# A change to a kernel

A Trainium2 kernel in Tile. Each change is traced through the code before it is run; then its result is given, and at the end why.

## The inputs

From the reference program:

~~~python
D_MODEL = 1024
BATCH = 1
SEQ = 512
DEPTH = 1
CHUNK = 64
QBLK = 128
A_QBLK = CHUNK
HEAD_DIM = 64
A_HEADS = 8
A_DIM = A_HEADS * HEAD_DIM
IDX_HEADS = 8
IDX_DIM = 64
TOPK_MAX = 256
B_HEADS = 8
B_DIM = B_HEADS * HEAD_DIM
C_HEADS = 4
C_HEAD_DIM = 128
C_DIM = C_HEADS * C_HEAD_DIM
N_MEM = 256
N_BRANCH = 3
D_FF = ((8 * D_MODEL // 3 + 255) // 256) * 256
REL_BUCKETS = 32
REL_MAX_DIST = 128
EPS = 1e-6
SPLIT_SIZES = (A_DIM, A_DIM, A_DIM, IDX_HEADS * IDX_DIM, IDX_DIM, IDX_HEADS,
               B_DIM, B_DIM, B_DIM, C_DIM, N_BRANCH * D_MODEL)
N_IN = sum(SPLIT_SIZES)
kernel_name = 'hybrid_dsa_stickbreak_memory_block'
_drawn_inputs = setup_inputs
def setup_inputs(seed: int = 0) -> dict:
    key = jax.random.key(seed)
    ks = jax.random.split(key, 20)
    f32 = jnp.float32
    def w(k, shape, fan_in):
        return jax.random.normal(k, shape, f32) * fan_in ** -0.5
    def gain(k, shape):
        return 1.0 + 0.02 * jax.random.normal(k, shape, f32)
    return {
        'x': jax.random.normal(ks[0], (BATCH, SEQ, D_MODEL), f32),
        'mem': jax.random.normal(ks[1], (BATCH, N_MEM, D_MODEL), f32),
        'rel_bias': 0.5 * jax.random.normal(ks[2], (REL_BUCKETS, A_HEADS), f32),
        'g_mix_pre': gain(ks[3], (DEPTH, D_MODEL)),
        'w_in': w(ks[4], (DEPTH, D_MODEL, N_IN), D_MODEL),
        'b_gate': 0.02 * jax.random.normal(ks[5], (DEPTH, N_BRANCH * D_MODEL), f32),
        'g_mem': gain(ks[6], (DEPTH, D_MODEL)),
        'w_mem_kv': w(ks[7], (DEPTH, D_MODEL, 2 * C_DIM), D_MODEL),
        'w_up_a': w(ks[8], (DEPTH, A_DIM, D_MODEL), A_DIM),
        'w_up_b': w(ks[9], (DEPTH, B_DIM, D_MODEL), B_DIM),
        'w_up_c': w(ks[10], (DEPTH, C_DIM, D_MODEL), C_DIM),
        'w_out': w(ks[11], (DEPTH, D_MODEL, D_MODEL), D_MODEL),
        'g_mix_post': gain(ks[12], (DEPTH, D_MODEL)),
        'g_ffn_pre': gain(ks[13], (DEPTH, D_MODEL)),
        'w_ffn_in': w(ks[14], (DEPTH, D_MODEL, 2 * D_FF), D_MODEL),
        'w_ffn_out': w(ks[15], (DEPTH, D_FF, D_MODEL), D_FF),
        'g_ffn_post': gain(ks[16], (DEPTH, D_MODEL)),
    }
def setup_inputs(seed=0):
    import zlib
    import numpy as np
    out = dict(_drawn_inputs(seed))
    spreads = {}
    factors = {'b_gate': 8.0,
     'g_mem': 8.0,
     'g_mix_post': 3.506,
     'g_ffn_pre': 3.314,
     'g_ffn_post': 17.545,
     'rel_bias': 4.773}
    for name, (base, spread) in spreads.items():
        noise = np.random.default_rng([zlib.crc32(name.encode()), seed]).standard_normal(out[name].shape)
        drawn = base * np.exp(spread * noise) if base else spread * noise
        out[name] = __import__('jax').numpy.asarray(drawn.astype(out[name].dtype))
    for name, factor in factors.items():
        out[name] = (out[name] * factor).astype(out[name].dtype)
    return out
~~~

## The kernel

This version passes the check below.

~~~python
from contextlib import ExitStack
import numpy as np
import concourse.bacc as bacc
import concourse.bass as bass
import concourse.tile as tile
from concourse import mybir
from concourse.bass_utils import run_bass_kernel_spmd
from concourse.masks import make_identity
F32 = mybir.dt.float32
F32R = mybir.dt.float32r
AF = mybir.ActivationFunctionType
OP = mybir.AluOpType
AX = mybir.AxisListType
P = 128
T = 512
D = 1024
NK = D // P
NT = T // P
DFF = 2816
NF = DFF // P
M = 256
EPS = 1e-6
BIG = 1e30
TAKEN = -3.4e38
REL = 640
GA, GB = 2.05, 1.85
FS, FM, GC, FC, FA, FB, FT, FR = 0.7, 50, 1.8, 2.0, 1.00, 2.20, 14, 1.0
FW = 10, 15, 99
C_AQ, C_AK, C_AV, C_IQ, C_IK, C_BQ, C_BK, C_BV, C_CQ, C_G = (
    0, 512, 1024, 1536, 2048, 2120, 2632, 3144, 3656, 4168)
BUCKET_START = (0, 1, 2, 3, 4, 5, 6, 7, 8, 12, 16, 23, 32, 46, 64, 91)
def rel_onehot():
    rel = 127 - np.arange(REL)
    b = np.searchsorted(np.asarray(BUCKET_START), np.abs(rel), side="right") - 1
    b = b + np.where(rel > 0, 16, 0)
    return (np.arange(32)[:, None] == b[None, :]).astype(np.float32)
class Layer:
    def __init__(self, ctx, tc, a):
        self.tc, self.nc, self.a = tc, tc.nc, a
        self.queue, self.owed, self.nw, self.late = [], 0.0, 0, None
        self.ordered = ExitStack()
        pool = lambda name, **kw: ctx.enter_context(tc.tile_pool(name=name, bufs=1, **kw))
        self.pool = pool
        self.const = pool("const")
        self.sb = pool("sb")
        self.ps = pool("ps", space=bass.MemoryType.PSUM)
        self.dram = pool("dram", space=bass.MemoryType.DRAM)
    BUFS = dict(h=8, act=22, wraw=3, wh=2, wl=2, lraw=2, pt=3, fin=4)
    LATE = ("lraw", "fin")
    def big(self, tag, dt=F32R):
        pool = self.att if tag == "pt" else self.late if tag in self.LATE else self.sb
        return pool.tile([P, 1024], dt, name=tag, tag=tag, bufs=self.BUFS[tag])
    def bank(self):
        return self.ps.tile([P, 512], F32, name="bank", tag="bank", bufs=8)
    def col(self, name, n=1, bufs=8):
        return self.sb.tile([P, n], F32, name=name, tag=name, bufs=bufs)
    def split(self, hi, lo, src, eng=None):
        self.nc.scalar.copy(hi, src)
        (eng or self.nc.vector).tensor_tensor(lo, src, hi.bitcast(F32), op=OP.subtract)
    def split_gain(self, hi, lo, src, g):
        self.nc.scalar.activation(hi, src, AF.Copy, scale=g)
        self.nc.vector.scalar_tensor_tensor(lo, src, g, hi.bitcast(F32), op0=OP.mult, op1=OP.subtract)
    def passes(self, out, pairs, first, last, **kw):
        n = len(pairs)
        for i, (sh, sl, mh, ml) in enumerate(pairs):
            self.nc.tensor.matmul(out, lhsT=sh, rhs=mh, start=first and i == 0, stop=False, **kw)
            self.nc.tensor.matmul(out, lhsT=sh, rhs=ml, start=False, stop=False, **kw)
            self.nc.tensor.matmul(out, lhsT=sl, rhs=mh, start=False, stop=last and i == n - 1, **kw)
    def load(self, src, kc, c, tag=None):
        self.nw += 1
        tag = tag or ("lraw" if self.late and self.nw % 2 else "wraw")
        raw = self.big(tag, F32)[:, :kc * c]
        self.nc.sync.dma_start(raw.rearrange("p (k c) -> p k c", c=c), src.rearrange("(k p) c -> p k c", p=P))
        return raw, c
    def parts(self, raw, tags=None, eng=None):
        raw, c = raw
        if tags is None and self.late and self.nw % 2:
            t = self.wide()
            v = [t[:, i:i + raw.shape[1]] for i in (0, 1024)]
        else:
            v = [self.big(t)[:, :raw.shape[1]] for t in tags or ("wh", "wl")]
        self.split(*v, raw, eng)
        return [x.rearrange("p (k c) -> p k c", c=c) for x in v]
    def wide(self):
        return self.late.tile([P, 2048], F32R, name="w2", tag="w2", bufs=4)
    def weights(self, src, kc, c):
        return self.parts(self.load(src, kc, c))
    def fill(self, us):
        self.owed += us
        while self.owed > 0 and self.queue:
            try:
                self.owed -= next(self.queue[0])
            except StopIteration:
                self.queue.pop(0)
        if not self.queue:
            self.owed = 0.0
    def drain(self, *gens):
        while self.queue and (not gens or any(g in self.queue for g in gens)):
            self.fill(1.0)
    def mix(self, a, b, n=1):
        for us in b:
            yield us + sum(next(a, 0.0) for _ in range(n))
        yield from a
    def add(self, *gens):
        self.queue += gens
        return gens[-1]
    def feat_k(self, out, w, acts, k, kc=NK, n=T, t0=0, c0=0, c=P):
        wh, wl = w
        self.passes(out, [(wh[:, k, c0:c0 + c], wl[:, k, c0:c0 + c],
                           acts[k][0][:, t0:t0 + n], acts[k][1][:, t0:t0 + n])], k == 0, k == kc - 1)
    def feat(self, out, w, acts, kc=NK, n=T, **kw):
        for k in range(kc):
            self.feat_k(out, w, acts, k, kc, n, **kw)
            if k % 2:
                yield 1.28 * n / T
    def pair(self, tag, n=T):
        t = self.big(tag)
        return t[:, 0:n], t[:, n:2 * n]
    def evac_q(self, ps, n):
        slot = self.big("act")
        e, o = slot[:, 0:n], slot[:, n:2 * n]
        self.split(e[0:64], e[64:128], ps[0:64])
        self.split(o[64:128], o[0:64], ps[64:128])
        return e, o
    def evac_k(self, ps):
        e, o = self.big("act"), self.att.tile([P, 2 * T], F32R, name="ko", tag="ko", bufs=5)
        for x, a, b in ((e, slice(0, 64), slice(64, 128)), (o, slice(64, 128), slice(0, 64))):
            self.split(x[a, 0:T], x[a, T:2 * T], ps[a])
            self.nc.sync.dma_start(x[b].bitcast(F32), x[a].bitcast(F32))
        return e, o
    def head_logits(self, out, q, k, s, h, n):
        x, y = q[h % 2][:, s], k[h % 2]
        self.nc.tensor.matmul(out, lhsT=x, rhs=y[:, 0:n], start=True, stop=False)
        self.nc.tensor.matmul(out, lhsT=x, rhs=y[:, T:T + n], start=False, stop=True)
    def feat_tiles(self, w_src, acts, out, js, n=T, t0=0, evac=None):
        per = T // n
        for j in js:
            w = self.weights(w_src[:, j * P:(j + 1) * P], NK, P)
            ps = self.bank()
            yield from self.feat(ps[:, 0:n], w, acts, n=n, t0=t0)
            if evac is not None:
                out[j] = evac(ps)
                continue
            if j % per == 0:
                slot = self.big("act")
            o = (j % per) * 2 * n
            out[j] = slot[:, o:o + n], slot[:, o + n:o + 2 * n]
            self.split(*out[j], ps[:, 0:n])
    def tok_tiles(self, w_src, acts, toks, out, heads=0):
        pss = [self.bank() for _ in toks]
        for kk in range(NK // 2):
            wh, wl = self.weights(w_src[kk * 256:(kk + 1) * 256, :], 2, 512)
            for t, ps in zip(toks, pss):
                s = slice(t * P, (t + 1) * P)
                for k2 in range(2):
                    k = 2 * kk + k2
                    ah, al = acts[k]
                    st, sp = k == 0, k == NK - 1
                    self.nc.tensor.matmul(ps, lhsT=ah[:, s], rhs=wh[:, k2], start=st, stop=False)
                    self.nc.tensor.matmul(ps, lhsT=ah[:, s], rhs=wl[:, k2], start=False, stop=False)
                    self.nc.tensor.matmul(ps, lhsT=al[:, s], rhs=wh[:, k2], start=False, stop=sp)
                yield 1.28
        for t, ps in zip(toks, pss):
            if heads:
                out[t] = self.big("act")
                v = out[t].rearrange("p (h c d) -> p h c d", h=heads, c=2)
                self.split(v[:, :, 0, :], v[:, :, 1, :], ps.rearrange("p (h d) -> p h d", h=heads))
            else:
                out[t] = self.pair("act")
                self.split(*out[t], ps)
    def squares(self, halves, both=False, to=None):
        ss = self.col("ss", 2)
        for c, x in enumerate(halves):
            if to is None:
                junk = self.sb.tile([P, 512], F32, name="junk", tag="gate", bufs=2)
            else:
                junk = to[:, c * 512:(c + 1) * 512]
            if both and c:
                self.nc.vector.tensor_tensor_reduce(junk, x, x, 1.0 / D, 0.0, OP.mult, OP.add, ss[:, c:c + 1])
            else:
                self.nc.scalar.activation(junk, x, AF.Square, scale=D ** -0.5, accum_out=ss[:, c:c + 1])
        return ss
    def rstd(self, ss):
        return self.rstd2(self.rstd1(ss))
    def rstd1(self, ss):
        ms, r = self.col("ms"), self.col("rs")
        self.nc.vector.tensor_scalar(ms, ss[:, 0:1], ss[:, 1:2], EPS, op0=OP.add, op1=OP.add)
        self.nc.gpsimd.tensor_tensor(r, ms, self.mhalf, op=OP.pow)
        return ms, r
    def rstd2(self, msr):
        (ms, r), t = msr, self.col("rt")
        self.nc.vector.scalar_tensor_tensor(t, r, ms, r, op0=OP.mult, op1=OP.mult)
        self.nc.vector.scalar_tensor_tensor(r, t, -3.0, r, op0=OP.add, op1=OP.mult)
        return r
    def scaled(self, out, x, r, eng=None):
        (eng or self.nc.vector).tensor_scalar(out, x, r, -0.5, op0=OP.mult, op1=OP.mult)
    def run(self):
        w_in, w_kv = self.a["w_in"], self.a["w_mem_kv"]
        late = ExitStack()
        att = ExitStack()
        self.att = att.enter_context(self.tc.tile_pool(name="att", bufs=1))
        with self.tc.manual_schedule(engines={mybir.EngineType.PE}):
            self.setup()
            memT, mk, mv, cq = [], {}, {}, {}
            self.index_keys(cq)
            xs = [self.load_rows(self.a["mem"], t) for t in range(2)]
            for x in xs:
                self.norm_in(x)
            self.iq = {}
            iqs = lambda js: self.feat_tiles(w_in[:, C_IQ:C_IQ + 512], self.hT, self.iq, js, T - P, P,
                                             lambda ps: self.evac_q(ps[:, 0:T - P], T - P))
            cqs = lambda js: self.feat_tiles(w_in[:, C_CQ:C_CQ + 512], self.hT, cq, js)
            mks = lambda js: self.feat_tiles(w_kv[:, 0:512], memT, mk, js, n=M)
            mvs = self.tok_tiles(w_kv[:, 512:1024], memT, (0, 1), mv)
            memTs = self.mem_T(xs, memT)
            iq = self.add(iqs(range(4)))
            kv = self.add(cqs((1,)), self.mix(memTs, cqs((2,)), 2), mks(range(4)), cqs((3,)), mvs)
            self.drain(iq)
            self.scores()
            self.drain(kv)
            a, aq = self.qkv(C_AQ, C_AK, C_AV)
            self.branch_c(cq, mk, mv)
            self.acc = {}
            self.add(self.merge(2, self.outC, "w_up_c"))
            self.drain(aq)
            self.select()
            self.fill(FM)
            b, bq = self.qkv(C_BQ, C_BK, C_BV)
            self.branch_a(*a)
            self.drain(bq)
            self.add(self.merge(0, self.outA, "w_up_a"))
            self.outB = []
            self.add(self.merge(1, self.outB, "w_up_b"))
            self.branch_b(*b)
            self.drain()
            att.close()
            self.late = late.enter_context(self.tc.tile_pool(name="late", bufs=1))
            self.mix_out()
            self.ffn()
        late.close()
    def setup(self):
        nc, a = self.nc, self.a
        w_in = a["w_in"]
        x = [self.load_rows(a["x"], t) for t in range(2)]
        rows = [self.const.tile([n, P], F32, name=f"rows{n}") for n in (8, 40)]
        row = lambda name: a[name].rearrange("(r p) -> r p", p=P)
        nc.scalar.dma_start(rows[0], row("g_mix_pre"))
        w_ik = self.load(w_in[:, C_IK:C_IK + 72], NK, 72)
        x += [self.load_rows(a["x"], t) for t in range(2, NT)]
        w_cq = self.load(w_in[:, C_CQ:C_CQ + P], NK, P)
        self.ident = self.const.tile([P, P], F32, name="ident")
        make_identity(nc, self.ident)
        self.diag = self.const.tile([P, 512], F32, name="diag")
        nc.gpsimd.memset(self.diag[:, 0:384], 0.0)
        nc.gpsimd.tensor_copy(self.diag[:, 384:512], self.ident)
        self.mhalf = self.const.tile([P, 1], F32, name="mhalf")
        nc.gpsimd.memset(self.mhalf, -0.5)
        self.cols = self.const.tile([P, 48], F32, name="cols")
        with self.tc.manual_schedule(engines={mybir.EngineType.DVE, mybir.EngineType.Activation, mybir.EngineType.Pool}):
            self.first(x, rows[0], w_ik, w_cq)
        for i, name, n in ((0, "g_mem", 8), (8, "g_ffn_pre", 8), (16, "b_gate", 24)):
            nc.sync.dma_start(rows[1][i:i + n], row(name))
        ps = self.bank()
        nc.tensor.transpose(ps[:, 0:40], rows[1], self.ident[0:40, 0:40])
        nc.vector.tensor_copy(self.cols[:, 8:48], ps[:, 0:40])
        rb = self.const.tile([32, 8], F32, name="rb")
        nc.sync.dma_start(rb, a["rel_bias"])
        oh = self.big("act", F32)[0:32, 0:REL]
        nc.sync.dma_start(oh, a["onehot"])
        rt = self.big("act", F32)[0:8, 0:REL]
        for c0, n in ((0, 512), (512, 128)):
            ps = self.bank()
            nc.tensor.matmul(ps[0:8, 0:n], lhsT=rb, rhs=oh[:, c0:c0 + n], start=True, stop=True)
            nc.vector.tensor_scalar(rt[:, c0:c0 + n], ps[0:8, 0:n], 8.0, None, op0=OP.mult)
        self.rel = self.dram.tile([8, REL], F32, name="rel")
        nc.sync.dma_start(self.rel, rt)
    def load_rows(self, src, t, tag="act"):
        x = self.big(tag, F32)
        self.nc.sync.dma_start(x, src[t * P:(t + 1) * P, :])
        return x
    def norm_in(self, x):
        self.scaled(x, x, self.rstd(self.squares([x[:, 0:512], x[:, 512:1024]])))
    def transposed(self, xs, k, g, hi, lo):
        n = len(xs) * P
        ps = self.bank()
        for t, x in enumerate(xs):
            self.nc.tensor.transpose(ps[:, t * P:(t + 1) * P], x[:, k * P:(k + 1) * P], self.ident)
        self.split_gain(hi, lo, ps[:, 0:n], self.cols[:, g + k:g + k + 1])
    def first(self, x, row, w_ik, w_cq):
        nc = self.nc
        self.hT = [self.pair("h") for _ in range(NK)]
        self.first_ps = self.bank(), self.bank()
        half = [slice(0, 256), slice(256, 512)]
        ms, bank = {}, {}
        def squares(t):
            ms[t] = self.squares([x[t][:, 0:512], x[t][:, 512:1024]], both=True)
        def mean(t):
            ms[t] = self.rstd1(ms[t])
        def scale(t):
            self.scaled(x[t], x[t], self.rstd2(ms[t]), nc.gpsimd if t > 1 else None)
        def trans(t, ks=range(NK)):
            for k in ks:
                b = t // 2, k
                if b not in bank:
                    bank[b] = self.bank()
                c = (t % 2) * P
                nc.tensor.transpose(bank[b][:, c:c + P], x[t][:, k * P:(k + 1) * P], self.ident)
        def split(pr, k):
            hi, lo = self.hT[k]
            self.split_gain(hi[:, half[pr]], lo[:, half[pr]], bank[pr, k][:, 0:256], self.cols[:, k:k + 1])
        def product(pr, i, k, w):
            c = (72, P)[i]
            self.feat_k(self.first_ps[i][0:c, half[pr]], w, self.hT, k, n=256, t0=256 * pr, c=c)
        squares(0)
        mean(0)
        ps = self.bank()
        nc.tensor.transpose(ps[:, 0:8], row, self.ident[0:8, 0:8])
        nc.vector.tensor_copy(self.cols[:, 0:8], ps[:, 0:8])
        squares(1)
        mean(1)
        scale(0)
        trans(0, range(5))
        scale(1)
        trans(1, range(5))
        trans(0, range(5, NK))
        trans(1, range(5, NK))
        ik = self.parts(w_ik, ("act", "act"), nc.gpsimd)
        squares(2)
        mean(2)
        split(0, 0)
        squares(3)
        split(0, 1)
        mean(3)
        scale(2)
        split(0, 2)
        split(0, 3)
        scale(3)
        split(0, 4)
        split(0, 5)
        cq = self.parts(w_cq, ("act", "act"), nc.gpsimd)
        split(0, 6)
        split(0, 7)
        for k in range(NK):
            product(0, 0, k, ik)
            if k > 3:
                trans(2, (k - 4,))
        for k in range(4):
            trans(3, (k,))
            split(1, k)
        for k in range(4, NK):
            trans(2, (k,))
            trans(3, (k,))
            split(1, k)
            product(0, 1, k - 4, cq)
        for k in range(4, NK):
            product(0, 1, k, cq)
        for i, w in enumerate((ik, cq)):
            for k in range(NK):
                product(1, i, k, w)
    def mem_T(self, xs, out):
        for k in range(NK):
            if k % 2 == 0:
                slot = self.big("act")
            o = (k % 2) * 512
            hi, lo = slot[:, o:o + M], slot[:, o + M:o + 2 * M]
            self.transposed(xs, k, 8, hi, lo)
            out.append((hi, lo))
            yield 0.25
    def index_keys(self, cq):
        nc = self.nc
        ps, ps0 = self.first_ps
        ik = self.big("act")
        kh, kl = ik[:, 0:T], ik[:, T:2 * T]
        self.ik = ik, ik
        self.split(kh[0:64], kl[0:64], ps[0:64])
        self.iwT = self.sb.tile([P, T], F32, name="iwT", tag="gate", bufs=2)
        nc.vector.tensor_copy(self.iwT[64:72], ps[64:72])
        nc.sync.dma_start(ik[64:128, :].bitcast(F32), ik[0:64, :].bitcast(F32))
        cq[0] = self.pair("act")
        self.split(*cq[0], ps0)
    def scores(self):
        nc, iq = self.nc, self.iq
        iw = self.const.tile([P, NT, 8], F32, name="iw")
        pt = self.bank()
        for i in range(NT):
            nc.tensor.transpose(pt[:, 8 * i:8 * i + 8], self.iwT[64:72, i * P:(i + 1) * P],
                                self.ident[64:72, 64:72])
        nc.vector.tensor_scalar(iw.rearrange("p i h -> p (i h)"), pt[:, 0:32], 8.0 ** -0.5, None, op0=OP.mult)
        self.score = [None]
        for i in range(1, NT):
            n = P * (i + 1)
            acc = self.const.tile([P, n], F32, name=f"score{i}")
            for h in range(8):
                q = slice((i - 1) * P, i * P)
                ps = self.bank()
                self.head_logits(ps[:, 0:n], iq[h // 2], self.ik, q, h, n)
                s = self.sb.tile([P, 512], F32, name="relu", tag="gate", bufs=2)
                nc.scalar.activation(s[:, 0:n], ps[:, 0:n], AF.Relu, scale=0.125)
                wcol = iw[:, i, h:h + 1]
                if h == 0:
                    nc.vector.tensor_scalar(acc, s[:, 0:n], wcol, None, op0=OP.mult)
                else:
                    nc.vector.scalar_tensor_tensor(acc, s[:, 0:n], wcol, acc, op0=OP.mult, op1=OP.add)
                self.fill(FS)
            self.score.append(acc)
    def select(self):
        nc = self.nc
        m0 = self.const.tile([P, P], F32, name="score0")
        nc.gpsimd.memset(m0, 0.0)
        nc.gpsimd.memset(m0[0:64, 64:128], -BIG)
        self.mask = [m0]
        for i in range(1, NT):
            n = P * (i + 1)
            s = self.score[i]
            nc.vector.memset(s[0:64, n - 64:n], -BIG)
            for _ in range(16):
                m8 = self.col("m8", 8, 2)
                nc.vector.max(m8, s)
                nc.vector.match_replace(out=s, in_to_replace=m8, in_values=s, imm_value=TAKEN)
            nc.vector.tensor_scalar(s, s, -3.39e38, -BIG, op0=OP.is_gt, op1=OP.mult)
            self.mask.append(s)
    def qkv(self, cq, ck, cv):
        w_in = self.a["w_in"]
        q, k, v = {}, {}, {}
        w = [w_in[:, c:c + 512] for c in (cq, ck, cv)]
        last = self.add(*(self.tok_tiles(w[2], self.hT, t, v, 8) for t in ((0, 1), (2, 3))),
                        *(self.feat_tiles(s, self.hT, o, (j,), evac=f) for j in range(4)
                          for s, o, f in ((w[0], q, lambda ps: self.evac_q(ps, T)), (w[1], k, self.evac_k))))
        return (q, k, v), last
    def logits(self, q, k, h, i):
        n = P * (i + 1)
        ps = self.bank()
        self.head_logits(ps[:, 0:n], q[h // 2], k[h // 2], slice(i * P, (i + 1) * P), h, n)
        return ps[:, 0:n]
    BANK = [(0, 0), (1, 0), (2, 0), (1, 384)]
    def values_T(self, p, b, pT):
        ps = self.bank()
        for j in ((0,), (1, 3), (2,))[b]:
            o = self.BANK[j][1]
            for i in range(j, NT):
                c = o + (i - j) * P
                self.nc.tensor.transpose(ps[:, c:c + P], p[i][:, j * P:(j + 1) * P], self.ident)
        w = (512, 512, 256)[b]
        hi, lo = self.pair("pt")
        self.split(hi[:, 0:w], lo[:, 0:w], ps[:, 0:w])
        pT.append((hi, lo))
    def values(self, pT, v, h, out):
        nc = self.nc
        ps = self.bank()
        for j in range(NT):
            b, o = self.BANK[j]
            n = (NT - j) * P
            w = v[j][:, h * P:(h + 1) * P]
            for i, part in enumerate(pT[b]):
                nc.tensor.matmul(ps[:, j * P:T], lhsT=w, rhs=part[:, o:o + n],
                                 start=j == 0 and i == 0, stop=j == NT - 1 and i == 1)
        t = self.att.tile([P, T], F32, name="vlow", tag="vlow", bufs=1)
        nc.scalar.copy(t[0:64], ps[64:128])
        if h % 2 == 0:
            self.vsum = self.att.tile([P, T], F32, name="vsum", tag="vsum", bufs=1)
        r = slice(64 * (h % 2), 64 * (h % 2) + 64)
        nc.vector.tensor_tensor(self.vsum[r], ps[0:64], t[0:64], op=OP.add)
        if h % 2:
            out.append(self.pair("act"))
            self.split(*out[h // 2], self.vsum)
    def heads(self, prob, v, out, gap, first):
        p, pT = {}, {}
        for s in range(9):
            if s < 8:
                p[s] = []
            if s:
                pT[s - 1] = []
            for i in range(NT):
                if s < 8:
                    p[s].append(prob(s, i))
                if s and i < 3:
                    self.values_T(p[s - 1], i, pT[s - 1])
                if s and i == 3:
                    self.values(pT[s - 1], v, s - 1, out)
                self.fill(gap)
            if s == 0:
                self.fill(first)
    def ptile(self, kind, i, extra=0):
        return self.att.tile([P, P * (i + 1) + extra], F32, name=f"{kind}{i}", tag=f"{kind}{i}",
                             bufs=2 if kind == "p" else 1)
    def branch_a(self, q, k, v):
        nc = self.nc
        self.outA = []
        toep = {}
        def prob(h, i):
            if i == 0:
                m = self.att.tile([P, T], F32, name="toep", tag="toep", bufs=1)
                src = self.rel[h:h + 1, 0:T]
                nc.sync.dma_start(m, bass.AP(tensor=src.tensor, offset=src.offset, ap=[[1, P], [1, T]]))
                toep[0] = m
            n = P * (i + 1)
            s = self.ptile("p", i)
            nc.gpsimd.tensor_tensor(s, toep[0][:, 0:n][:, ::-1], self.mask[i], op=OP.add)
            lg = self.logits(q, k, h, i)
            mn, sm, rc = self.col("mn"), self.col("sm"), self.col("rc")
            nc.vector.tensor_tensor_reduce(s, lg, s, -0.125, 3e38, OP.add, OP.min, mn)
            nc.scalar.activation(s, s, AF.Exp, bias=mn, scale=-1.0, accum_out=sm)
            nc.vector.reciprocal(rc, sm)
            nc.vector.tensor_scalar(s, s, rc, None, op0=OP.mult)
            return s
        self.heads(prob, v, self.outA, GA, FA)
    def branch_b(self, q, k, v):
        nc = self.nc
        def prob(h, i):
            n = P * (i + 1)
            lg = self.logits(q, k, h, i)
            e = self.ptile("e", i, 1)
            be = self.ptile("p", i)
            nc.gpsimd.memset(e[:, n:n + 1], 0.0)
            nc.scalar.activation(e[:, 0:n], lg, AF.Sigmoid, scale=-0.125)
            nc.scalar.activation(be, lg, AF.Sigmoid, scale=0.125)
            dg = self.diag[:, 512 - n:512]
            nc.vector.tensor_tensor_scan(e[:, 0:n][:, ::-1], e[:, 0:n][:, ::-1], dg[:, ::-1], 0.0,
                                         op0=OP.mult, op1=OP.add)
            nc.gpsimd.tensor_tensor(be, be, e[:, 1:n + 1], op=OP.mult)
            return be
        self.heads(prob, v, self.outB, GB, FB)
    def branch_c(self, cq, mk, mv):
        nc = self.nc
        sc = float(P) ** -0.5
        self.outC = []
        p = {}
        def prob(h, i):
            qh, ql = cq[h]
            s = slice(i * P, (i + 1) * P)
            lg = self.bank()[:, 0:M]
            self.passes(lg, [(qh[:, s], ql[:, s], *mk[h])], True, True)
            mn, sm, rc = self.col("mn"), self.col("sm"), self.col("rc")
            nc.vector.tensor_reduce(mn, lg, AX.X, OP.max)
            nc.vector.tensor_scalar(mn, mn, -sc, None, op0=OP.mult)
            if h % 2:
                o = M if i == 1 else 0
                tl = p[h][0][0] if i == 1 else self.ptile("e", (3, 3, 2, 1)[i], 1)
            else:
                o = (i % 2) * M
                tl = p[h][i - 1][0] if i % 2 else self.ptile("p", 3)
            p[h].append((tl, o))
            t = tl[:, o:o + M]
            nc.scalar.activation(t, lg, AF.Exp, bias=mn, scale=sc, accum_out=sm)
            nc.vector.reciprocal(rc, sm)
            nc.scalar.activation(t, t, AF.Copy, scale=rc)
        def trans(h, m, pT):
            ps = self.bank()
            for i in range(NT):
                tl, o = p[h][i]
                nc.tensor.transpose(ps[:, i * P:(i + 1) * P], tl[:, o + m * P:o + m * P + P], self.ident)
            pT.append(self.pair("pt"))
            self.split(*pT[m], ps)
        for st in range(5):
            h = st - 1
            p[st], pT = [], []
            for i in range(NT):
                if st < 4:
                    prob(st, i)
                if st and i < 2:
                    trans(h, i, pT)
                if st and i == 3:
                    ps = self.bank()
                    f = slice(h * P, (h + 1) * P)
                    self.passes(ps, [(mv[m][0][:, f], mv[m][1][:, f], *pT[m]) for m in range(2)], True, True)
                    self.outC.append(self.pair("act"))
                    self.split(*self.outC[h], ps)
                self.fill(GC)
            if st == 0:
                self.fill(FC)
    def merge(self, b, out, wu):
        nc, a = self.nc, self.a
        if b == 1:
            self.mT = []
        gates = {}
        def gate(j):
            c = C_G + b * D + j * P
            gw = self.weights(a["w_in"][:, c:c + P], NK, P)
            ps = self.bank()
            yield from self.feat(ps, gw, self.hT)
            gates[j] = self.sb.tile([P, T], F32, name="gate", tag="gate", bufs=2)
            nc.scalar.activation(gates[j], ps, AF.Sigmoid, bias=self.cols[:, 24 + b * 8 + j:25 + b * 8 + j])
        yield from gate(0)
        for j in range(NK):
            if j + 1 < NK:
                yield from gate(j + 1)
            w = self.weights(a[wu][:, j * P:(j + 1) * P], 4, P)
            y = self.bank()
            yield from self.feat(y, w, out, kc=4)
            g = gates[j]
            if b == 2:
                if j % 2 == 0:
                    slot = self.big("act", F32)
                self.acc[j] = slot[:, (j % 2) * T:(j % 2 + 1) * T]
                nc.vector.tensor_tensor(self.acc[j], y, g, op=OP.mult)
            else:
                nc.vector.tensor_tensor(g, y, g, op=OP.mult)
                nc.gpsimd.tensor_tensor(self.acc[j], self.acc[j], g, op=OP.add)
            if b == 1:
                self.mT.append(self.pair("act"))
                self.split(*self.mT[j], self.acc[j])
    def grow(self, name, tag):
        g = self.big(tag, F32)
        self.nc.sync.dma_start(g, self.a[name].rearrange("(o d) -> o d", o=1).broadcast_to([P, D]))
        return g
    def tok_pair(self, w_src, acts, nk, toks, tail=0, keep=0):
        pss = [[self.bank() for _ in range(2)] for _ in toks]
        kept, self.kept = self.kept, {}
        order = [*kept, *(k for k in range(nk) if k not in kept)]
        def one(k, w, t, ps, cs):
            wh, wl = w
            ah, al = acts[k]
            s = slice(t * P, (t + 1) * P)
            for st_, mv_, f, l in ((ah, wh, True, False), (ah, wl, False, False), (al, wh, False, True)):
                for c in cs:
                    self.nc.tensor.matmul(ps[c], lhsT=st_[:, s], rhs=mv_[:, 0, c * 512:(c + 1) * 512],
                                          start=f and k == order[0], stop=l and k == order[-1])
        load = lambda k: kept[k] if k in kept else self.weights(w_src[k * P:(k + 1) * P, :], 1, 1024)
        for i, k in enumerate(order[:nk - tail]):
            w = load(k)
            if i >= nk - keep:
                self.kept[k] = w
            for t, ps in zip(toks, pss):
                one(k, w, t, ps, (0, 1))
            yield 2.56
        ws = {k: load(k) for k in order[nk - tail:]}
        if self.tail:
            self.tail()
        for t, ps in zip(toks, pss):
            for c in range(2):
                for k, w in ws.items():
                    one(k, w, t, ps, (c,))
                    yield 0.64
            if ws:
                self.done(t, ps)
        if not ws:
            for t, ps in zip(toks, pss):
                self.done(t, ps)
    def prods(self, ps, grow):
        ts = []
        for c in range(2):
            t = self.sb.tile([P, 512], F32, name="prod", tag="gate", bufs=2)
            self.nc.vector.scalar_tensor_tensor(t, ps[c], -0.5, grow[:, c * 512:(c + 1) * 512],
                                                op0=OP.mult, op1=OP.mult)
            ts.append(t)
        return ts
    def residual(self, ts, r, x, store=None):
        nc = self.nc
        for c, t in enumerate(ts):
            s = slice(c * 512, (c + 1) * 512)
            nc.vector.scalar_tensor_tensor(x[:, s], t, r, x[:, s], op0=OP.mult, op1=OP.add)
            if store is not None:
                (nc.sync, nc.scalar)[c].dma_start(store[:, s], x[:, s])
    def post_norm(self, ps, grow, x, store=None):
        r = self.rstd(self.squares(ps))
        self.residual(self.prods(ps, grow), r, x, store)
    NFIRST = 3
    def mix_out(self):
        nc, a = self.nc, self.a
        gp = self.grow("g_mix_post", "act")
        self.h2 = [self.pair("h") for _ in range(NK)]
        self.x1 = [self.load_rows(a["x"], t, "fin") for t in range(NT)]
        xn, ss, r, ts, bank = {}, {}, {}, {}, {}
        self.first_ffn = []
        def square(t):
            xn[t] = self.big("act", F32)
            ss[t] = self.squares(bank[t], to=xn[t])
        def prods(t):
            ts[t] = self.prods(bank[t], gp)
        def root(t):
            r[t] = self.rstd1(ss[t])
        def residual(t):
            self.residual(ts[t], self.rstd2(r[t]), self.x1[t])
        def square2(t):
            x = self.x1[t]
            ss[t] = self.squares([x[:, 0:512], x[:, 512:1024]], both=True, to=xn[t])
        def scale(t):
            self.scaled(xn[t], self.x1[t], self.rstd2(r[t]))
        def ends(t):
            if t not in xn:
                square(t)
            square(t + 1)
            if t not in ts:
                prods(t)
                root(t)
                residual(t)
            prods(t + 1)
            root(t + 1)
            square2(t)
            root(t)
            residual(t + 1)
            square2(t + 1)
            scale(t)
            root(t + 1)
            scale(t + 1)
        engines = {mybir.EngineType.DVE, mybir.EngineType.Activation, mybir.EngineType.Pool}
        def done(t, ps):
            bank[t] = ps
            if t == 1:
                with self.tc.manual_schedule(engines=engines):
                    ends(0)
            if t == 2:
                square(2)
                prods(2)
                root(2)
                residual(2)
            if t == 3:
                ends(2)
        def to_h2(pr):
            s = slice(256 * pr, 256 * pr + 256)
            for k in range(NK):
                hi, lo = self.h2[k]
                self.transposed((xn[2 * pr], xn[2 * pr + 1]), k, 16, hi[:, s], lo[:, s])
                yield 0.25
        def tail():
            self.first_ffn.append(self.ffn_weights(2, ("act", "act")))
            self.ordered.enter_context(self.tc.manual_schedule(engines=engines))
        self.done, self.kept, self.tail = done, {}, None
        for pr in range(2):
            us = 0.0
            if pr == 1:
                self.tail = tail
            for t in self.tok_pair(a["w_out"], self.mT, NK, (2 * pr, 2 * pr + 1), tail=2 * pr, keep=4 * (1 - pr)):
                us += t
                if pr == 0 and us > FW[len(self.first_ffn)]:
                    self.first_ffn.append(self.ffn_weights(len(self.first_ffn), ("act", "act")))
                if pr == 1 and us > FT:
                    self.fill(FR * t / 2.56)
            if pr == 0:
                self.add(to_h2(0))
        self.tail = None
        self.drain()
        self.last_h2 = to_h2(1)
    def ffn_weights(self, j, tags=None):
        return [self.parts(self.load(self.a["w_ffn_in"][:, c:c + P], NK, P), tags) for c in (j * P, DFF + j * P)]
    def right_sides(self):
        nc, a, b = self.nc, slice(0, 256), slice(256, 512)
        y = {p: [tuple(x[:, t] for x in self.h2[f + k]) for k in range(4)]
             for p, f, t in ((1, 0, a), (2, 4, a), (3, 4, b))}
        y |= {p: [] for p in (4, 5, 6, 7)}
        for i in range(2):
            r = [self.big("act", F32).rearrange("p (k t) -> p k t", k=2) for _ in range(2)]
            for f in range(2):
                for k in range(2):
                    hi, lo = self.h2[4 * f + 2 * i + k]
                    nc.gpsimd.tensor_tensor(r[f][:, k], hi.bitcast(F32), lo.bitcast(F32), op=OP.add)
            (y11, y12), (y21, y22) = ([x[:, :, a], x[:, :, b]] for x in r)
            for out, u, v in ((y11, y12, y11), (y12, y22, y12), (y22, y22, y11), (y21, y21, y22)):
                nc.vector.tensor_tensor(out, u, v, op=OP.subtract)
            for x, ps in zip(r, ((5, 7), (4, 6))):
                t = [self.big("act").rearrange("p (k t) -> p k t", k=2) for _ in range(2)]
                self.split(*t, x)
                for p, c in zip(ps, (a, b)):
                    y[p] += [tuple(v[:, k, c] for v in t) for k in range(2)]
        return y
    def left_sides(self, j):
        nc = self.nc
        g = self.load(self.a["w_ffn_in"][:, j * P:j * P + P], NK, P, "wraw")[0]
        u = self.load(self.a["w_ffn_in"][:, DFF + j * P:DFF + j * P + P], NK, P, "lraw")[0]
        x, h = {}, (slice(0, 512), slice(512, 1024))
        def cut(t, n, ps):
            for i, p in enumerate(ps):
                x[p] = tuple(t[:, c:c + 512] for c in (512 * i, n + 512 * i))
        def both(src, *ps):
            t = self.wide()
            self.split(t[:, 0:1024], t[:, 1024:2048], src)
            cut(t, 1024, ps)
        both(g, 1, 2)
        s12, s34 = self.big("wl", F32), self.big("wl", F32)
        for t, c, a, b, op in ((s12, 0, u[:, h[0]], u[:, h[1]], OP.add), (s12, 1, s12[:, h[0]], g[:, h[0]], OP.subtract),
                               (s34, 0, g[:, h[0]], u[:, h[0]], OP.subtract), (s34, 1, g[:, h[1]], s12[:, h[1]], OP.subtract)):
            nc.vector.tensor_tensor(t[:, h[c]], a, b, op=op)
        both(s12, 5, 6)
        both(s34, 7, 3)
        t = self.big("wh")
        self.split(t[:, h[0]], t[:, h[1]], u[:, h[1]])
        cut(t, 512, (4,))
        return x
    def product(self, out, x, y, first):
        for k in range(4):
            a = slice(k * P, k * P + P)
            self.passes(out, [(x[0][:, a], x[1][:, a], *y[k])], first and k == 0, k == 3,
                        skip_group_check=not first)
    def seven(self, j, y, f):
        nc, x = self.nc, self.left_sides(j)
        px, py, pz = (self.bank()[:, 0:256] for _ in range(3))
        s1, s2, s3 = (self.late.tile([P, 256], F32, name=n, tag=n, bufs=1 + (n == "s3")) for n in ("s1", "s2", "s3"))
        g = self.sb.tile([P, T], F32, name="silu", tag="gate", bufs=2)
        self.product(px, x[1], y[1], True)
        nc.scalar.copy(s1, px)
        self.product(pz, x[5], y[5], True)
        nc.scalar.copy(s3, pz)
        yield
        self.product(py, x[2], y[2], True)
        nc.vector.tensor_tensor(g[:, 0:256], py, s1, op=OP.add)
        self.product(px, x[6], y[6], False)
        nc.scalar.copy(s2, px)
        yield
        self.product(pz, x[3], y[3], False)
        nc.vector.tensor_tensor(g[:, 256:512], pz, s2, op=OP.add)
        nc.scalar.activation(g, g, AF.Silu)
        yield
        self.product(px, x[7], y[7], False)
        nc.vector.tensor_tensor(s3, px, s3, op=OP.add)
        nc.vector.tensor_tensor(f[:, 256:512], g[:, 256:512], s3, op=OP.mult)
        yield
        self.product(px, x[4], y[4], False)
        nc.vector.tensor_tensor(f[:, 0:256], g[:, 0:256], px, op=OP.mult)
        yield
    def gated(self, pss, f):
        sg = self.sb.tile([P, T], F32, name="silu", tag="gate", bufs=2)
        self.nc.scalar.activation(sg, pss[0], AF.Silu)
        self.nc.vector.tensor_tensor(f, sg, pss[1], op=OP.mult)
    def blocks(self, js, y, out):
        prev = iter(())
        for j in js:
            g = self.seven(j, y, out(j))
            for _ in range(2):
                next(g)
                next(prev, None)
            next(g)
            prev = g
        for _ in prev:
            pass
    def ffn(self):
        nc, a = self.nc, self.a
        w_out = a["w_ffn_out"]
        fT = []
        def out(j):
            if j % 2 == 0:
                self.slot = self.big("act", F32)
            fT.append(self.slot[:, (j % 2) * T:(j % 2 + 1) * T])
            return fT[j]
        def products(pss, ws, t):
            c = slice(256 * t, 256 * t + 256)
            for ps, w in zip(pss, ws):
                yield from self.feat(ps[:, c], w, self.h2, t0=256 * t, n=256)
        run = lambda g: [None for _ in g]
        first = []
        for j, w in enumerate(self.first_ffn):
            u = (self.bank(), self.bank()), w
            for i, _ in enumerate(products(*u, 0)):
                if j == self.NFIRST - 1 and i in (5, 7):
                    next(self.last_h2)
            first.append(u)
        pss, ws = first[0]
        for k in range(NK):
            if k + 2 < NK:
                next(self.last_h2)
            for ps, w in zip(pss, ws):
                self.feat_k(ps[:, 256:512], w, self.h2, k, n=256, t0=256)
        self.ordered.close()
        self.gated(pss, out(0))
        y = self.right_sides()
        for j, u in enumerate(first[1:], 1):
            run(products(*u, 1))
            self.gated(u[0], out(j))
        self.blocks(range(self.NFIRST, NF), y, out)
        gp = self.grow("g_ffn_post", "h")
        def done(t, ps):
            self.post_norm(ps, gp, self.x1[t], a["out"][t * P:(t + 1) * P, :])
        self.done = done
        pairs = {}
        class Parts:
            def __getitem__(_, k):
                if k not in pairs:
                    pairs[k] = self.pair("act")
                    self.split(*pairs[k], fT[k])
                return pairs[k]
        run(self.tok_pair(w_out, Parts(), NF, range(NT), tail=4))
def kernel(**inputs):
    nc = bacc.Bacc("TRN2", target_bir_lowering=False, num_devices=1, dynamic_dma_scratch_size=1024)
    arrays = {}
    for name, v in inputs.items():
        v = np.ascontiguousarray(np.asarray(v))
        if name not in ("rel_bias",):
            v = v[0]
        arrays[name] = v
    arrays["onehot"] = rel_onehot()
    aps = {n: nc.dram_tensor(f"in_{n}_dram", v.shape, F32, kind="ExternalInput").ap()
           for n, v in arrays.items()}
    aps["out"] = nc.dram_tensor("out_0_dram", (T, D), F32, kind="ExternalOutput").ap()
    with tile.TileContext(nc) as tc, ExitStack() as ctx:
        Layer(ctx, tc, aps).run()
    r = run_bass_kernel_spmd(nc, [{f"in_{n}_dram": v for n, v in arrays.items()}], core_ids=[0])
    return r.results[0]["out_0_dram"].reshape(1, T, D)
~~~

## The check

Each version is built for the chip and then run in the instruction-level simulator with its race detector on. The run must end, and the outputs must be finite and agree with the reference within bounds. A version can fail by a data race, a semaphore race, a deadlock, NaN or inf, wrong values, a read of memory that it has not written, or a refusal by the build. The simulator fills memory that was never written with NaN and refuses most reads of bytes that still belong to an earlier tile. Tile gives a tile its slot at its first write; tiles of one tag take their slots in the order in which the code first writes them, while other ready work may be reordered; a deadlock over slots is found when the kernel is built.

## Change 1, to the kernel above

~~~diff
--- before.py
+++ after.py
@@ -24,7 +24,7 @@
 TAKEN = -3.4e38
 REL = 640
 GA, GB = 2.05, 1.85
-FS, FM, GC, FC, FA, FB, FT, FR = 0.7, 50, 1.8, 2.0, 1.00, 2.20, 14, 1.0
+FS, FM, GC, FC, FA, FB, FT, FR = 0.7, 50, 1.8, 2.0, 1.00, 2.20, 12, 1.0
 FW = 10, 15, 99
 C_AQ, C_AK, C_AV, C_IQ, C_IK, C_BQ, C_BK, C_BV, C_CQ, C_G = (
     0, 512, 1024, 1536, 2048, 2120, 2632, 3144, 3656, 4168)
@@ -38,7 +38,7 @@
     def __init__(self, ctx, tc, a):
         self.tc, self.nc, self.a = tc, tc.nc, a
         self.queue, self.owed, self.nw, self.late = [], 0.0, 0, None
-        self.ordered = ExitStack()
+        self.ordered, self.ahead = ExitStack(), {}
         pool = lambda name, **kw: ctx.enter_context(tc.tile_pool(name=name, bufs=1, **kw))
         self.pool = pool
         self.const = pool("const")
@@ -615,6 +615,7 @@
                 for c in cs:
                     self.nc.tensor.matmul(ps[c], lhsT=st_[:, s], rhs=mv_[:, 0, c * 512:(c + 1) * 512],
                                           start=f and k == order[0], stop=l and k == order[-1])
+        kept, self.ahead = {**kept, **self.ahead}, {}
         load = lambda k: kept[k] if k in kept else self.weights(w_src[k * P:(k + 1) * P, :], 1, 1024)
         for i, k in enumerate(order[:nk - tail]):
             w = load(k)
@@ -624,8 +625,6 @@
                 one(k, w, t, ps, (0, 1))
             yield 2.56
         ws = {k: load(k) for k in order[nk - tail:]}
-        if self.tail:
-            self.tail()
         for t, ps in zip(toks, pss):
             for c in range(2):
                 for k, w in ws.items():
@@ -657,6 +656,8 @@
     NFIRST = 3
     def mix_out(self):
         nc, a = self.nc, self.a
+        self.ordered.enter_context(self.tc.manual_schedule(engines={
+            mybir.EngineType.DVE, mybir.EngineType.Activation, mybir.EngineType.Pool, mybir.EngineType.SP}))
         gp = self.grow("g_mix_post", "act")
         self.h2 = [self.pair("h") for _ in range(NK)]
         self.x1 = [self.load_rows(a["x"], t, "fin") for t in range(NT)]
@@ -693,12 +694,14 @@
             scale(t)
             root(t + 1)
             scale(t + 1)
-        engines = {mybir.EngineType.DVE, mybir.EngineType.Activation, mybir.EngineType.Pool}
+        def ahead(*ks):
+            for k in ks:
+                self.ahead[k] = self.weights(a["w_out"][k * P:(k + 1) * P, :], 1, 1024)
         def done(t, ps):
             bank[t] = ps
             if t == 1:
-                with self.tc.manual_schedule(engines=engines):
-                    ends(0)
+                ends(0)
+                ahead(2, 3)
             if t == 2:
                 square(2)
                 prods(2)
@@ -712,23 +715,21 @@
                 hi, lo = self.h2[k]
                 self.transposed((xn[2 * pr], xn[2 * pr + 1]), k, 16, hi[:, s], lo[:, s])
                 yield 0.25
-        def tail():
-            self.first_ffn.append(self.ffn_weights(2, ("act", "act")))
-            self.ordered.enter_context(self.tc.manual_schedule(engines=engines))
-        self.done, self.kept, self.tail = done, {}, None
+        self.done, self.kept = done, {}
         for pr in range(2):
             us = 0.0
-            if pr == 1:
-                self.tail = tail
             for t in self.tok_pair(a["w_out"], self.mT, NK, (2 * pr, 2 * pr + 1), tail=2 * pr, keep=4 * (1 - pr)):
                 us += t
                 if pr == 0 and us > FW[len(self.first_ffn)]:
                     self.first_ffn.append(self.ffn_weights(len(self.first_ffn), ("act", "act")))
+                    if len(self.first_ffn) == 2:
+                        ahead(0, 1)
                 if pr == 1 and us > FT:
                     self.fill(FR * t / 2.56)
+                    if not self.queue and len(self.first_ffn) == 2:
+                        self.first_ffn.append(self.ffn_weights(2, ("act", "act")))
             if pr == 0:
                 self.add(to_h2(0))
-        self.tail = None
         self.drain()
         self.last_h2 = to_h2(1)
     def ffn_weights(self, j, tags=None):
~~~

### Trace

1. The diff in order.
 - `FT` goes from 14 to 12: the point in the second pair where queued work and the third FFN weights start.
 - `self.ahead = {}` is a new dictionary of prefetched weight views.
 - In `tok_pair`, `kept` is merged with `self.ahead`, and the latter is emptied.
 - The `self.tail()` call goes.
 - `mix_out` enters `self.ordered` at its start, for DVE, Activation, Pool and now SP.
 - `tail()` and the inner `with` around `ends(0)` go.
 - `ahead(*ks)` loads w_out rows through `self.weights`, touching tags `wraw`/`lraw` and `wh`/`wl` or `w2`. It is called with (0, 1) after the second FFN prefetch and with (2, 3) in `done` at t == 1.
 - The third `ffn_weights` moves into the second pair's loop (tags `act`).

2. `FT` and the third prefetch. In pair 1, `order[:6]` yields 2.56 six times, so `us` is 12.8 after the fifth, and `self.fill` gets 1.0 there. `to_h2(0)` has eight steps of 0.25, so four run, then four at 15.36. The next yield, 0.64, asks for 0.25 more; the generator ends, is popped, and the queue is empty. `len(self.first_ffn) == 2` then holds, so `ffn_weights(2, ...)` is traced exactly once. `ffn` still finds three entries, as `NFIRST` expects.

3. Are the `act` slots enough at that point? `mT` takes 8, `gp` 1, two FFN blocks 2 * 4 = 8, and `xn[0]`, `xn[1]` 2, making 19 of 22. The third block needs 4, or 23. By then the transposes that read `xn[0]` and `xn[1]` are already traced on PE ahead of the remaining tail products, so a slot comes free without waiting on anything later. This place closes.

4. The merge of names. In pair 1, `kept` starts as the four entries saved by pair 0, so `order` is [4, 5, 6, 7, 0, 1, 2, 3]. The merge follows and adds 0 to 3, so `load(k)` returns a stored view for all eight. `order` is fixed before the merge and still names each k once, so `start` falls on k = 4 and `stop` on k = 3. Pair 0 begins with both dictionaries empty. The naming is sound, which moves the question to the storage: all eight w_out chunks are to be held from pair 0 into pair 1.

5. Which storage each chunk gets. `load` does `self.nw += 1`. `parts` without tags takes `self.wide()` when `self.nw % 2`, else `("wh", "wl")`. `self.late` is set before `mix_out`. Thus consecutive `weights` calls alternate between one `w2` tile (bufs=4) and one `wh` plus one `wl` (2 each). Each `ffn_weights` call makes two loads into `act`, leaving the parity as it was. `load_rows` and `grow` do not touch `nw`.

6. Pair 0 by hand: `tail=0`, `keep=4`, so chunks at i >= 4 go into `self.kept`.
 - i = 0..3: chunks 0 to 3, two of them in `wh`/`wl`, with last reads in their own iteration. `us` = 10.24 > 10, so FFN block 0.
 - i = 4, 5: chunks 4 and 5, both kept; exactly one is in `wh`/`wl`; call it A. `us` = 12.8, then 15.36 > 15, so FFN block 1, and the length becomes 2.
 - `ahead(0, 1)` runs now; one of the two is in `wh`/`wl`: B. Its only matmul readers are pair 1's products.
 - i = 6, 7: chunks 6 and 7, both kept; one is in `wh`/`wl`: C. Its readers are pair 0's products for that chunk and pair 1's.
 - `done(1, ...)`: `ahead(2, 3)`, one in `wh`/`wl`: D.
 If chunk 4 falls on the even count then A, B, C, D are 4, 0, 6, 2; otherwise 5, 1, 7, 3. Either way there is one of each.

7. Can C get a slot? `wh` has 2. Chunks 0 to 3 release theirs as pair 0 proceeds, so A and B take both. The first write of C is `nc.scalar.copy(hi, src)` in `split`, and it needs A or B released. A's last reader is pair 1's `one(k, w, t, ps, (0, 1))` on chunk 4 or 5; B's readers are on chunk 0 or 1 in pair 1. Both release only after pair 1 matmuls.

8. Can pair 1 matmuls run before C exists? `run` holds `manual_schedule` over PE for the whole body, so PE takes instructions in code order. Pair 0's matmuls on C stand before every pair 1 matmul. The loop is: C's write waits on the release of A or B; that waits on a pair 1 matmul; that stands behind pair 0's matmul on C; that reads what C's write produces. No schedule of other engines breaks this, since tiles of one tag are first written in code order and PE's order is fixed.

9. Did the former version face the same count? It kept chunks 4 to 7 only, two of them in `wh`/`wl`, exactly filling 2 slots, and loaded 0 to 3 in pair 1 after the products on 4 and 5 were traced. Those products free slots without needing the new tiles, so the cycle is created by the `ahead` calls. The `w2` side, by contrast, holds four tiles in four slots and fits.

10. Remaining places. The new SP ordering puts loads in code order; `wraw` (3) and `lraw` (2) are released by their splits, so raw buffers alone do not cycle. The removed `tail()` carried no data wait, since Tile derives the semaphores. `ahead` uses the same engines and shapes, [128, 1024], as an ordinary chunk load, so operand legality is unchanged.

11. Weighing. One fault was found, and it is certain: four long-lived `wh`/`wl` pairs are required where two slots exist, with a reader order on PE that forbids releasing the first before the third is written. It should be met while the build assigns slots, before any value is computed. The forecast is a deadlock over `wh`/`wl` slots.

Verdict before the run: it deadlocks (chance of passing: 4 in 100).

### Result

The version deadlocked.

~~~text
DeadlockException: Deadlock detected!
Tile wh_5226 (needed by I-5228, InstTensorCopy from kernel.py::58) is waiting for a slot of tag 'wh' (without tag= or offset=, a tile's tag is its name) of pool 'sb' (bufs=2); all of that tag's slots are held by wh_5168, wh_5215.
Tile lraw_5451 (needed by I-5452, InstDMACopy from kernel.py::73) is waiting for a slot of tag 'lraw' (without tag= or offset=, a tile's tag is its name) of pool 'late' (bufs=2); all of that tag's slots are held by lraw_5242, lraw_5321.
Tile wraw_5916 (needed by I-5917, InstDMACopy from kernel.py::73) is waiting for a slot of tag 'wraw' (without tag= or offset=, a tile's tag is its name) of pool 'sb' (bufs=3); all of that tag's slots are held by wraw_5224, wraw_5315, wraw_5445.
If the tiles on a line above must be live at the same time, raise bufs= for their tag or give some of them another tag.
  line 884, in kernel: with tile.TileContext(nc) as tc, ExitStack() as ctx:
~~~

## Trying a fix

Steps 6 to 8 found this fault: wh_5226 is C, and wh_5168 and wh_5215, filling bufs=2, are A and B. D would also wait for a slot, but pair 0 does not read it. The repair must put early chunks in `w2`; this patch also traces chunks 2 and 3 after the products that free its slots.

~~~diff
--- before.py
+++ after.py
@@ -75,5 +75,5 @@
     def parts(self, raw, tags=None, eng=None):
         raw, c = raw
-        if tags is None and self.late and self.nw % 2:
+        if tags == "w2" or tags is None and self.late and self.nw % 2:
             t = self.wide()
             v = [t[:, i:i + raw.shape[1]] for i in (0, 1024)]
@@ -616,6 +616,6 @@
                     self.nc.tensor.matmul(ps[c], lhsT=st_[:, s], rhs=mv_[:, 0, c * 512:(c + 1) * 512],
                                           start=f and k == order[0], stop=l and k == order[-1])
-        kept, self.ahead = {**kept, **self.ahead}, {}
-        load = lambda k: kept[k] if k in kept else self.weights(w_src[k * P:(k + 1) * P, :], 1, 1024)
+        load = lambda k: (kept[k] if k in kept else self.ahead.pop(k) if k in self.ahead
+                          else self.weights(w_src[k * P:(k + 1) * P, :], 1, 1024))
         for i, k in enumerate(order[:nk - tail]):
             w = load(k)
@@ -697,10 +697,9 @@
         def ahead(*ks):
             for k in ks:
-                self.ahead[k] = self.weights(a["w_out"][k * P:(k + 1) * P, :], 1, 1024)
+                self.ahead[k] = self.parts(self.load(a["w_out"][k * P:(k + 1) * P, :], 1, 1024), "w2")
         def done(t, ps):
             bank[t] = ps
             if t == 1:
                 ends(0)
-                ahead(2, 3)
             if t == 2:
                 square(2)
@@ -725,4 +724,6 @@
                     if len(self.first_ffn) == 2:
                         ahead(0, 1)
+                if pr == 1 and 10 < us < 12:
+                    ahead(2, 3)
                 if pr == 1 and us > FT:
                     self.fill(FR * t / 2.56)
~~~

Across the pairs, `wh`/`wl` hold two kept chunks and `w2` holds two kept chunks plus 0 and 1: two of two and four of four. At `us` 10.24 the products on 4 to 7 are traced, so 2 and 3 find two `w2` slots. Two loads per call keep the parity of `nw`. No space is added. The `act` count touches 22 at `xn[2]`, and the new SP order could hide a second fault, but every slot wait now looks backward. Chance of passing: 85 in 100.

The patched version passed the check.

The pass confirms that six early views fit, and that chunks 2 and 3 fit once pair 1's products on chunks 4 to 7 are traced; no run tested either move alone, and the patched version was not run on a chip. The patch cures the fault and gives up storing chunks 2 and 3 before pair 1. "The repair must put early chunks in `w2`" is too strong: by step 9's count, dropping `ahead` would also remove this cycle, though that was not run. The forecast's "every slot wait now looks backward" was counted only for `wh`/`wl`, `w2` and `act`. Its `act` count of 22 at `xn[2]` is too high: it keeps all eight `mT` tiles, but by then only `mT[2]` and `mT[3]` still have products to be traced, so 16 tiles must hold slots there.

## Why change 1 failed

A tile with a reader in the next pair holds its slot until that reader is done. A later tile of its tag that this pair still reads must therefore find another slot, because PE takes matmuls in code order. The two slots are in `BUFS`, and the order comes from `manual_schedule` in `run`. Before the change, only two of the chunks kept by `keep=4` used `wh`/`wl`; chunks 0 to 3 were loaded again after pair 1's first products were traced.

On a chip. The build stops while the instructions are being ordered, so no program exists and nothing reaches a chip.

The trace in hindsight. Steps 6 to 8 decided it, and they hold. Step 3's count of 19, and 23 with the third block, is too high: when that block is traced, the last products on six of the eight `mT` tiles have been traced too. Its conclusion that the `act` slots are enough stands. The result settles the parity that step 6 left open: between `wh_5168` and `wh_5215` the ids leave room for exactly the rest of chunk 4, all of chunk 5, FFN block 1 and chunk 0's raw tile with its DMA, so A, B, C, D are 4, 0, 6, 2. Step 9's `w2` count also holds: chunks 5, 1, 7 and 3 would fill four slots. Step 10's remark that raw buffers alone do not cycle agrees with the message, whose `lraw` and `wraw` waits are likely consequences of the stalled splits. No second fault showed: the patched version keeps the SP ordering, the moved third FFN block and `FT` at 12, and passes.

To carry over. When a change prefetches weights for a later pass beside tiles already kept for it, count per tag every tile whose last reader is in that later pass, following the parity that picks the tag, and check whether PE's code order puts a read of a not-yet-written tile of that tag before the release.
